# A change to a kernel

A Trainium2 kernel in raw Bass. Each change is traced through the code before it is run; then its result is given, and at the end why.

## The inputs

From the reference program:

~~~python
D_MODEL = 1024
BATCH = 1
SEQ = 512
DEPTH = 1
HEAD_DIM = 64
RWKV_WIDTH = D_MODEL // 2
RWKV_HEADS = RWKV_WIDTH // HEAD_DIM
DECAY_LORA = 64
ICLR_LORA = 64
RWKV_GN_EPS = 64e-5
NSA_WIDTH = D_MODEL // 4
NSA_HEADS = NSA_WIDTH // HEAD_DIM
N_BRANCH = 3
CMP_BLOCK = 32
CMP_STRIDE = 16
SEL_BLOCK = 64
SEL_TOPK = 16
WINDOW = 512
MEM_LEN = 256
MEM_WIDTH = D_MODEL // 4
MEM_HEADS = 4
MEM_HEAD_DIM = MEM_WIDTH // MEM_HEADS
MIX_WIDTH = RWKV_WIDTH + NSA_WIDTH + MEM_WIDTH
ROPE_THETA = 500000.0
ROPE_DIM = HEAD_DIM // 4
Q_BLOCK = 128
NORM_EPS = 1e-6
NEG_INF = -1e30
FORCE_SCORE = 1e4
RWKV_SIZES = (RWKV_WIDTH, RWKV_WIDTH, RWKV_WIDTH, RWKV_WIDTH, DECAY_LORA, ICLR_LORA)
NSA_SIZES = (NSA_WIDTH, NSA_WIDTH, NSA_HEADS * N_BRANCH) + (HEAD_DIM,) * 6
MEM_SIZES = (MEM_WIDTH, MEM_WIDTH)
RWKV_COLS = sum(RWKV_SIZES)
NSA_COLS = sum(NSA_SIZES)
MEM_COLS = sum(MEM_SIZES)
IN_COLS = RWKV_COLS + NSA_COLS + MEM_COLS
DEPTH_2 = 2
N_MIXERS = 2
N_HGRN_LAYERS = DEPTH_2 // 2
def setup_inputs(seed=0):
    out = dict(first_inputs(seed))
    for name, value in second_inputs(seed + 1).items():
        if name != "x":
            out[name + "_2"] = value
    return out
def setup_inputs(seed=0):
    import zlib
    import numpy as np
    out = dict(_drawn_inputs(seed))
    spreads = {}
    factors = {'rwkv_w_up': 8.0,
     'rwkv_k_k': 4.885,
     'rwkv_k_a': 3.099,
     'rwkv_ln_w': 4.143,
     'rwkv_ln_b': 8.0,
     'nsa_gate_b': 6.118,
     'nsa_out_g': 4.246,
     'mem_norm_g': 2.758,
     'mem_out_g': 4.009,
     'att_g_cq_2': 8.0,
     'att_w_iq_2': 3.383,
     'att_g_ik_2': 8.0,
     'att_b_ik_2': 8.0,
     'hgrn_lb_logits_2': 4.644,
     'hgrn_g_norm_2': 8.0}
    for name, (base, spread) in spreads.items():
        noise = np.random.default_rng([zlib.crc32(name.encode()), seed]).standard_normal(out[name].shape)
        drawn = base * np.exp(spread * noise) if base else spread * noise
        out[name] = jnp.asarray(drawn.astype(out[name].dtype))
    for name, factor in factors.items():
        out[name] = (out[name] * factor).astype(out[name].dtype)
    return out
~~~

## The kernel

This version passes the check below. Parts that the changes do not touch are left out, as marked.

~~~python
from contextlib import ExitStack
import numpy as np
import concourse.bass as bass
from concourse import mybir
F32 = mybir.dt.float32
F32R = mybir.dt.float32r
I32 = mybir.dt.int32
ALU = mybir.AluOpType
ACT = mybir.ActivationFunctionType
AX = mybir.AxisListType
P = 128
T = 512
QT = T // P
D = 1024
KT = D // P
HALVES = slice(0, 64), slice(64, P)
M = 256
HD = 64
# ... lines 19 to 23 left out
PN_Q, PN_G, PN_C, PN_S, PN_W, PM_Q, PM_G = 17, 19, 21, 22, 23, 24, 26
# ... lines 25 to 30 left out
    at, plan = 0, {}
# ... lines 32 to 48 left out
class Ctx:
# ... lines 50 to 52 left out
        self.bank = [ctx.enter_context(nc.psum_tensor(f"bank{i}", [P, T], F32)) for i in range(8)]
# ... lines 54 to 58 left out
    def sb(self, name, shape, dt=F32):
        return self.ctx.enter_context(self.nc.sbuf_tensor(name, shape, dt))
    def sem(self, name):
        self.stage_sems.append(self.nc.alloc_semaphore(name))
        return self.stage_sems[-1]
# ... lines 64 to 67 left out
    def load_slabs(self, sp, first, last):
        def load(n, i, j):
            s = n % RING
            if n >= RING:
                sp.wait_ge(self.slab_split, i * RING + (n - RING + 1))
# ... lines 73 to 92 left out
    def cast_slab(self, act, n, i=0):
# ... lines 94 to 96 left out
        act.activation(self.parts[:, self.place_of(n), 0, :, :], self.ring[:, n % RING, :, :], ACT.Copy).then_inc(self.slab_cast, 1)
# ... lines 98 to 107 left out
def product(pe, out, w, x, start, stop):
    pe.matmul(out, w[0], x[0], start=start, stop=False, skip_group_check=True)
    pe.matmul(out, w[0], x[1], start=False, stop=False, skip_group_check=True)
    return pe.matmul(out, w[1], x[0], start=False, stop=stop, skip_group_check=True)
def warm(c, pe, bank, n):
    for _ in range(n):
        pe.matmul(bank[:, 0:2 * P], con(c, "ident"), c.cst[:, 0:2, :], start=True, stop=True)
class TileParts:
    def __init__(self, c, tag, src, hi, lo):
        self.src, self.hi, self.lo = src, hi, lo
        self.cast, self.split = c.sem(f"{tag}_cast"), c.sem(f"{tag}_split")
    def scalar(self, act, k):
        act.activation(self.hi[:, k, :], self.src[:, k, :], ACT.Copy).then_inc(self.cast, 1)
    def vector(self, dve, k):
        dve.wait_ge(self.cast, k + 1)
        dve.tensor_tensor(self.lo[:, k, :], self.src[:, k, :], self.hi[:, k, :].bitcast(F32), ALU.subtract).then_inc(self.split, 1)
    def wait(self, pe, k):
        pe.wait_ge(self.split, k + 1)
    def tile(self, k):
        return self.hi[:, k, :], self.lo[:, k, :]
def first_pair(c, pe, slab, x):
    for u in range(2):
        c.slab_wait(pe, slab + u)
    for k in range(KT):
        x.wait(pe, k)
# ... lines 133 to 148 left out
class Chain:
    def __init__(self, eng, sem):
        self.eng, self.sem, self.n = eng, sem, 0
    def link(self, ins):
        self.n += 1
        ins.then_inc(self.sem, 1)
        self.eng.wait_ge(self.sem, self.n)
def alloc(c):
# ... lines 157 to 161 left out
    c.km = c.sb("km", [P, 2, M])
    c.vm = c.sb("vm", [P, 2, 4 * HD])
# ... lines 164 to 172 left out
    with ExitStack() as plain:
        c.h, c.y, c.big, c.work = (plain.enter_context(c.nc.sbuf_tensor(n, s, F32)) for n, s in shapes.items())
    c.hr, c.yr, c.bigr, c.workr = (c.sb(f"{n}_parts", s, F32R) for n, s in shapes.items())
    c.pcb = c.sin
    c.reset = c.cos
    c.maskf = c.big[:, 31, :]
# ... lines 179 to 184 left out
def wk(c, at, *shape):
    n = int(np.prod(shape))
    v = c.work[:, at:at + n]
    if len(shape) == 1:
        return v
    names = "abcd"[:len(shape)]
    return v.rearrange(f"p ({' '.join(names)}) -> p {' '.join(names)}", **dict(zip(names[1:], shape[1:])))
def wkr(c, at, *shape):
    n = int(np.prod(shape))
    names = "abcd"[:len(shape)]
    return c.workr[:, at:at + n].rearrange(f"p ({' '.join(names)}) -> p {' '.join(names)}", **dict(zip(names[1:], shape[1:])))
def parts_of(c, tag, src):
    return TileParts(c, tag, src, c.hr, c.yr)
def stage_in(c):
# ... lines 199 to 214 left out
    with nc.Block() as block:
        @block.sync
        def _(sp):
            for i in range(KT // 2):
                sp.dma_start(c.x[:, 2 * i:2 * i + 2, :], a["xt"][:, 2 * i:2 * i + 2, :]).then_inc(x_loaded[i], 16)
            c.load_slabs(sp, 0, n_mem + 4)
        @block.scalar
        def _(act):
# ... lines 223 to 247 left out
            act.activation(c.big[:, PR_WA, :], c.bank[0][:, :], ACT.Copy, scale=c.omu[:, PR_WA:PR_WA + 1]).then_inc(scaled, 1)
            act.wait_ge(stats, 1)
            act.activation(root_m, c.bank[6][:, 0:M], ACT.Sqrt, bias=c.eps[:, 0:1], scale=1.0 / D).then_inc(roots, 1)
# ... lines 251 to 267 left out
        def _(pool):
            for j, v in enumerate((EPS, 1e-5, 64e-5, float(np.pi / 2))):
                ins = pool.memset(c.eps[:, j:j + 1], v)
            ins.then_inc(consts, 1)
            norm.pool(pool)
            for k in range(KT):
                hp.vector(pool, k)
        @block.tensor
        def _(pe):
            pe.wait_ge(loaded, 16 * tables)
            norm.tensor(pe, x_loaded)
            def tile(u, i):
                c.slab_wait(pe, n_in + u, i)
                for k in range(KT):
                    mm = product(pe, c.bank[u][:, :], c.slab_parts(n_in + u, k), hp.tile(k), k == 0, k == KT - 1)
                mm.then_inc(c.slab_done, 1)
# ... lines 284 to 296 left out
            for j in range(2):
                c.slab_wait(pe, n_mem + j)
                pe.wait_ge(free[j], IN_TILES // RING)
                for k in range(KT):
                    mem.wait(pe, k)
# ... lines 302 to 323 left out
        def _(dve):
# ... lines 325 to 351 left out
            for t in range(PR_WA + 1, IN_TILES):
                c.split_slab(dve, n_in + t + PARTS)
                c.slab_done_wait(dve, n_in + t)
                dve.tensor_copy(c.big[:, t, :], c.bank[t % RING][:, :]).then_inc(free[t % RING], 1)
# ... lines 356 to 364 left out
CH = 64
# ... lines 366 to 376 left out
def stage_rwkv_prep(c):
    nc = c.nc
    v = rwkv_views(c)
    ar, bk, sig, cum, iclr, tmp = (v[n] for n in ("ar", "bk", "sig", "cum", "iclr", "tmp"))
# ... lines 381 to 386 left out
    with nc.Block() as block:
        @block.sync
        def _(sp):
            sp.dma_start(c.reset[:, :], c.a["reset"]).then_inc(reset_in, 16)
# ... lines 391 to 410 left out
        def _(pool):
            for m in range(4):
                pool.wait_ge(summed, m + 1)
                pool.tensor_tensor(c.h[:, 4 + m, :], cum[:, m, :], sig[:, m, :], ALU.subtract).then_inc(excl, 1)
            for m in range(4):
                pool.wait_ge(inc_out, 3 * m + 3)
                pool.tensor_tensor(ar[:, m, :, 1, :], r[:, m, :].rearrange("p (c s) -> p c s", s=CH),
                                   sig[:, m, :].rearrange("p (c s) -> p c s", s=CH), ALU.mult)
        @block.tensor
        def _(pe):
            for m in range(4):
                pe.wait_ge(sq_out, m + 1)
                pe.matmul(c.bank[4 + m][:, :], con(c, "blk"), c.h[:, m, :], start=True, stop=True).then_inc(norm_made, 1)
            pe.wait_ge(tanh, 1)
            for m in range(4):
                for j in range(2):
                    if m >= 2:
                        pe.wait_ge(up_out, 2 * (m - 2) + j + 1)
                    rows = slice(HD * j, HD * j + HD)
                    pe.matmul(c.bank[2 * (m % 2) + j][:, :], c.wup[rows, m * P:(m + 1) * P], wa[rows, 0, :],
                              start=True, stop=True).then_inc(up_made, 1)
            for m in range(4):
                pe.wait_ge(rk_out, m + 1)
                pe.matmul(c.bank[m][:, :], con(c, "blk"), iclr[:, m, :], start=True, stop=True).then_inc(rk_made, 1)
# ... lines 435 to 475 left out
def stage_rwkv_chunks(c):
# ... lines 477 to 494 left out
    out_at, turn, before, held = {}, {}, {}, {}
# ... lines 496 to 511 left out
    started, half = c.sem("rc_started"), c.sem("rc_state_half")
# ... lines 513 to 519 left out
    def heads(x, h):
# ... lines 521 to 526 left out
    with nc.Block() as block:
        @block.sync
        def _(sp):
            c.load_slabs(sp, PLAN["out"], PLAN["out"] + RING)
        @block.tensor
        def _(pe):
# ... lines 533 to 536 left out
            for key in steps:
# ... lines 538 to 541 left out
                if name in ("ga", "gb"):
                    for h in range(4):
                        rows = slice(0, HD) if name == "ga" else slice(HD, P)
# ... lines 545 to 547 left out
                elif name in ("ma", "mb"):
                    for h in range(4):
                        rows = slice(0, HD) if name == "ma" else slice(HD, P)
# ... lines 551 to 639 left out
        def _(act):
            dest = {"p1": "pa", "p1t": "pat", "p2": "pb", "p2t": "pbt", "p3t": "pat", "et": "et", "x": "pa", "x2t": "pbt"}
            for key in steps:
# ... lines 643 to 650 left out
                elif name == "vt":
                    act.activation(sv[ch % 3][HD:P, :], bank(key)[HD:P, :], ACT.Copy).then_inc(act_out, 1)
                elif name == "bt":
                    act.activation(bt[ch % 3], bank(key)[:, :], ACT.Copy).then_inc(act_out, 1)
                elif name == "uy":
                    act.activation(u[0:HD, :], bank(key)[0:HD, :], ACT.Copy).then_inc(act_out, 1)
                elif name == "y":
                    act.activation(ysb[HD:P, :], bank(key)[HD:P, :], ACT.Copy).then_inc(act_out, 1)
        @block.gpsimd
        def _(pool):
            h8 = lambda x: x[0:HD, :].rearrange("p (h t) -> p h t", h=8)
            mask = lambda n: con(c, n)[0:HD, 0:HD].unsqueeze(1).to_broadcast([HD, 8, HD])
            for s in range(NCH + 2):
                if s < NCH:
# ... lines 665 to 668 left out
                    pool.tensor_tensor(h8(b["du"]), q, mask("dmask_u"), ALU.mult).then_inc(pool_in, 1)
                    pool.tensor_tensor(h8(b["ou"]), q, mask("omask_u"), ALU.mult).then_inc(pool_in, 1)
                    pool.wait_ge(pool_in, 3 * s + 1)
                    pool.tensor_tensor(h8(b["r"]), h8(b["du"]), mask("ident"), ALU.add).then_inc(pool_in, 1)
# ... lines 673 to 679 left out
        def _(dve):
# ... lines 681 to 689 left out
            for key in steps:
# ... lines 691 to 695 left out
                if name in ("ga", "gb"):
                    odd = name == "gb"
                    ins = dve.tensor_tensor(gm[ch % 3][:, odd:8:2, :], bank(key)[:, :].rearrange("p (h t) -> p h t", h=4),
                                            con(c, "gmask").unsqueeze(1).to_broadcast([P, 4, P]), ALU.mult)
                elif name in ("ma", "mb"):
                    odd = name == "mb"
# ... lines 702 to 718 left out
                elif name == "st":
# ... lines 720 to 722 left out
                    else:
                        need(dve, "st", ch - 1)
                        dve.tensor_tensor(st, bank(key)[:, :], st, ALU.add).then_inc(half, 1)
                        dve.wait_ge(half, ch)
# ... lines 727 to 730 left out
class Unit:
    def __init__(self, q, k, keys, mask, vals, keep=None):
        self.q, self.k, self.keys, self.mask, self.vals, self.keep = q, k, keys, mask, vals, keep
        self.parts = [(j * P, min(P, keys - j * P)) for j in range((keys + P - 1) // P)]
class Attend:
# ... lines 736 to 738 left out
    def __init__(self, c, tag, units, at, group, finishes, fill=None, scale=HD ** -0.5):
        self.c, self.units, self.group, self.finishes, self.scale = c, units, group, finishes, scale
        self.fill = fill or {}
        sem = lambda n: c.sem(f"{tag}_{n}")
        self.scored, self.maxed, self.exped, self.kept = sem("scored"), sem("maxed"), sem("exped"), sem("kept")
# ... lines 744 to 747 left out
        n = len(units)
        self.low, self.den, self.inv = (wk(c, at + 9 * T, 3, 128)[:, i, 0:n] for i in range(3))
        self.kept_to = [sum(1 for u in units[:i + 1] if u.keep is not None) for i in range(n)]
        self.link = None
    def weights(self, i):
        return self.e[i % self.WEIGHTS][:, 0:self.units[i].keys]
    def wait_weights(self, eng, n):
        if self.units[n].keep is not None:
# ... lines 756 to 758 left out
    def tensor_turn(self, pe, n):
        c, units = self.c, self.units
        if n < len(units):
            u = units[n]
# ... lines 763 to 773 stand in the diff
            if i >= 3:
                pe.wait_ge(self.copied, i - 2)
            warm(c, pe, b, self.fill.get(i, 0))
            self.wait_weights(pe, i)
            for j, w in units[i].parts:
                mm = pe.transpose(b[0:w, j:j + P], self.weights(i)[:, j:j + w], con(c, "ident"))
            mm.then_inc(self.turned, 1)
        if 0 <= n - self.SUM < len(units):
            i = n - self.SUM
            u, g, at = units[i], i // self.group, i % self.group * HD
# ... lines 784 to 787 left out
            for x, (j, w) in enumerate(u.parts):
                for half in (0, HD):
                    mm = pe.matmul(out[half:half + HD, at:at + HD], self.t[i % self.TURNS][0:w, j + half:j + half + HD],
                                   u.vals[x], start=x == 0, stop=x == len(u.parts) - 1, skip_group_check=True)
            mm.then_inc(self.summed, 1)
    def scalar_turn(self, act, n):
        units = self.units
        if n < len(units):
# ... lines 796 to 799 left out
        if 0 <= n - self.TURN < len(units):
# ... lines 801 to 805 left out
            w, cols = parts[0][1], len(parts) * P
            act.activation(self.t[i % self.TURNS][0:w, 0:cols], self.c.bank[self.TURNED[i % 3]][0:w, 0:cols], ACT.Copy)\
               .then_inc(self.copied, 1)
    def vector_turn(self, dve, n):
        units = self.units
        if self.link is None:
            self.link = Chain(dve, self.chain)
        ch = self.link
        if n < len(units):
            u = units[n]
            dve.wait_ge(self.scored, n + 1)
            if n >= self.WEIGHTS:
                dve.wait_ge(self.turned, n - self.WEIGHTS + 1)
            dve.tensor_tensor_reduce(self.weights(n), self.c.bank[self.SCORES[n % 3]][:, 0:u.keys], u.mask, -self.scale, 3e38,
                                     ALU.add, ALU.min, self.low[:, n:n + 1]).then_inc(self.maxed, 1)
        if 0 <= n - 1 < len(units) and units[n - 1].keep is not None:
            e = self.weights(n - 1)
            dve.wait_ge(self.exped, n)
            dve.tensor_tensor_reduce(e, e, units[n - 1].keep, 1.0, 0.0, ALU.mult, ALU.add, self.den[:, n - 1:n]).then_inc(self.kept, 1)
        if 0 <= n - self.SUM < len(units) and (n - self.SUM + 1) % self.group == 0:
# ... lines 826 to 828 left out
            if units[i].keep is not None:
                ch.link(dve.tensor_scalar(den, den, 1e-30, None, ALU.max))
            ch.link(dve.reciprocal(inv, den))
            dve.wait_ge(self.summed, i + 1)
            pv = self.c.bank[self.OUT[g % 2]][:, 0:self.group * HD].rearrange("p (h d) -> p h d", d=HD)
            self.finishes[g](dve, ch, pv, inv).then_inc(self.finished, 1)
# ... lines 835 to 840 stand in the diff
    mean_made, centred, sq_out, var_made, root_out, scaled, affine, silu, ch_s = (c.sem(f"ro_{n}") for n in
        ("mean_made", "centred", "sq_out", "var_made", "root_out", "scaled", "affine", "silu", "chain"))
# ... lines 843 to 850 stand in the diff
    pairs = [(c.big[:, PN_Q, :], qr[:, 0, :], P), (c.big[:, PN_Q + 1, :], qr[:, 1, :], P),
             (c.big[0:HD, PN_S, :], ks[0:HD, :], HD), (c.big[0:HD, PN_W, :], kw[0:HD, :], HD)]
    with nc.Block() as block:
        @block.sync
        def _(sp):
            for dst, src in ((c.cos[:, :], a["cosn"]), (c.sin[:, :], a["sinn"]), (c.maskf[:, :], a["maskf"]),
                             (pos, a["cpos"]), (w1, a["cw1"]), (w2k[0:HD, :], a["cw2k"]), (w2v[0:HD, :], a["cw2v"]),
                             (wk(c, 6016, 2, QT, NC), a["cmask"])):
# ... lines 859 to 865 stand in the diff
            for m in range(4):
                pe.matmul(c.bank[m][:, :], con(c, "blk"), yt[:, m, :], start=True, stop=True).then_inc(mean_made, 1)
            for i, (src, _, n) in enumerate(pairs):
# ... lines 869 to 872 left out
            for i, t in enumerate((PN_S, PN_W)):
                pe.wait_ge(sind, i + 1)
                for q in range(QT):
                    mm = pe.transpose(c.bank[4 + i][:, q * P:(q + 1) * P], c.big[:, t, q * P:(q + 1) * P], con(c, "ident"))
# ... lines 877 to 879 left out
            for i in range(2):
                rows = slice(HD * i, HD * i + HD)
                for l in range(32):
                    mm = pe.matmul(c.bank[6 + i][0:HD, 0:NC], w1[rows, l, :], ub[rows, l, :], start=l == 0, stop=l == 31)
                mm.then_inc(h_made, 1)
            pe.wait_ge(h_out, 2)
            pe.matmul(c.bank[6][:, 64:64 + NC], w2k[0:HD, :], hc[0:HD, 0, :], start=True, stop=True).then_inc(kv_made, 1)
            pe.matmul(c.bank[7][0:NC, 64:128], hc[0:HD, 1, :], w2v[0:HD, :], start=True, stop=True).then_inc(kv_made, 1)
        @block.scalar
        def _(act):
            for g in (*range(PR_G, PR_G + 4), PN_G, PN_G + 1, PM_G, PM_G + 1):
                act.activation(c.big[:, g, :], c.big[:, g, :], ACT.Silu).then_inc(silu, 1)
# ... lines 892 to 897 left out
            for i, (t, v) in enumerate(((PN_S, vs), (PN_W, vw))):
                act.wait_ge(vt_made, i + 1)
                act.activation(v, c.bank[4 + i][:, :].rearrange("p (q d) -> p q d", q=QT)[:, :, HD:P], ACT.Copy)
            for m in range(4):
                act.wait_ge(scaled, m + 1)
                act.activation(yt[:, m, :], yt[:, m, :], ACT.Identity, bias=vec(c, "ln_b", m), scale=vec(c, "ln_w", m))\
                   .then_inc(affine, 1)
            for i in range(2):
# ... lines 906 to 916 stand in the diff
        @block.vector
        def _(dve):
            ch = Chain(dve, ch_s)
# ... lines 920 to 924 left out
            src = c.big[:, PN_C, :]
            for l0 in (0, 16):
                ins = dve.tensor_tensor(ub[:, l0:l0 + 16, :], src[:, l0:l0 + 16 * NC].rearrange("p (j l) -> p l j", l=16),
                                        pos[:, l0:l0 + 16].unsqueeze(2).to_broadcast([P, 16, NC]), ALU.add)
            ins.then_inc(ub_out, 1)
            for i, (_, dst, n) in enumerate(pairs):
                b = c.big[0:n, i, :]
                dve.wait_ge(rot, i + 1)
                dve.tensor_tensor(b, c.bank[4 + i][0:n, :], c.sin[0:n, :], ALU.mult).then_inc(sind, 1)
            for i, (_, dst, n) in enumerate(pairs):
                dve.wait_ge(sind, i + 1)
                dve.wait_ge(cosd, i + 1)
                dve.tensor_tensor(dst, dst, c.big[0:n, i, :], ALU.add).then_inc(roped, 1)
# ... lines 938 to 943 left out
            for m in range(4):
                dve.wait_ge(affine, m + 1)
                ch.link(dve.tensor_tensor(c.y[:, m, :], c.y[:, m, :], yt[:, m, :], ALU.add))
                dve.tensor_tensor(c.y[:, m, :], c.y[:, m, :], c.big[:, PR_G + m, :], ALU.mult)
def stage_nsa(c):
# ... lines 949 to 961 stand in the diff
    def gated(q, b):
        def finish(dve, ch, pv, inv):
# ... lines 964 to 967 left out
            ch.link(dve.tensor_tensor(tmp, pv, spread(g), ALU.mult))
            return dve.tensor_tensor(dst, dst, tmp, ALU.add)
# ... lines 970 to 972 left out
            return dve.tensor_tensor(out[:, q, 4:8, :], pv, spread(inv), ALU.mult)
        return finish
# ... lines 975 to 987 stand in the diff
    sq = wk(c, 8576, QT, 8 * HD)
    with nc.Block() as block:
        @block.sync
        def _(sp):
            pass
        @block.tensor
        def _(pe):
            for n in at.turns():
                at.tensor_turn(pe, n)
            for q in range(QT):
                pe.wait_ge(o_sem, 4 + q)
                for m in range(4):
                    mm = pe.transpose(c.bank[q][:, m * P:(m + 1) * P],
                                      out[:, q, 2 * m:2 * m + 2, :].rearrange("p h d -> p (h d)"), con(c, "ident"))
                mm.then_inc(turned, 1)
        @block.scalar
        def _(act):
            for n in at.turns():
                at.scalar_turn(act, n)
            act.wait_ge(o_sem, 2)
            act.activation(ssq, ssq, ACT.Sqrt, bias=c.eps[:, 0:1], scale=1.0 / HD).then_inc(root, 1)
# ... lines 1009 to 1037 left out
    def __init__(self, c, tag, squares, at, kind, g, b=None, eps=1):
        self.squares = squares
        self.c, self.kind, self.g, self.b, self.eps = c, kind, g, b, eps
        sem = lambda n: c.sem(f"{tag}_{n}")
# ... lines 1042 to 1065 left out
        one = con(c, "ones")[:, 0:1]
# ... lines 1067 to 1089 left out
    def scalar(self, act, ahead=None):
        c, st = self.c, self.st
        if ahead:
            for n in range(PARTS):
                c.cast_slab(act, ahead + n)
        act.wait_ge(self.root, 1)
        act.activation(st[:, 3, :], st[:, 2, :], ACT.Sqrt, bias=c.eps[:, self.eps:self.eps + 1]).then_inc(self.root, 1)
    def vector(self, dve, ahead=None):
        c, st = self.c, self.st
        ch = Chain(dve, self.chain)
# ... lines 1100 to 1117 left out
class Apply:
# ... lines 1119 to 1122 left out
    def vector(self, dve):
        c, n = self.c, self.n
        if n.kind == "rms":
            for k in range(KT):
                dve.scalar_tensor_tensor(c.x[:, k, :], c.x[:, k, :], vec(c, n.g[0], n.g[1] + k), c.bank[2][:, :],
                                         ALU.mult, ALU.mult).then_inc(self.normed, 1)
            return
        for k in range(KT + 1):
            if k < KT:
                dve.tensor_tensor(c.x[:, k, :], c.x[:, k, :], c.bank[2][:, :], ALU.mult).then_inc(self.scaled, 1)
            if k >= 1:
                dve.wait_ge(self.scaled, k)
                dve.tensor_tensor(c.x[:, k - 1, :], c.x[:, k - 1, :], c.bank[3][:, :], ALU.add).then_inc(self.normed, 1)
    def scalar(self, act):
        c, n = self.c, self.n
        for k in range(KT):
            act.wait_ge(self.normed, k + 1)
            if n.kind == "rms":
                act.activation(c.hr[:, k, :], c.x[:, k, :], ACT.Copy).then_inc(self.final, 1)
                continue
            affine = dict(bias=vec(c, n.b[0], n.b[1] + k), scale=vec(c, n.g[0], n.g[1] + k))
            if self.parts:
                act.activation(c.hr[:, k, :], c.x[:, k, :], ACT.Identity, **affine).then_inc(self.cast, 1)
                act.wait_ge(self.cast, k + 1)
            act.activation(c.x[:, k, :], c.x[:, k, :], ACT.Identity, **affine).then_inc(self.final, 1)
    def pool(self, pool):
        c = self.c
        for k in range(KT):
            pool.wait_ge(self.final, k + 1)
            pool.tensor_tensor(c.yr[:, k, :], c.x[:, k, :], c.hr[:, k, :].bitcast(F32), ALU.subtract).then_inc(self.split, 1)
    def wait(self, pe, k):
        pe.wait_ge(self.split, k + 1)
    def tile(self, k):
        return self.c.hr[:, k, :], self.c.yr[:, k, :]
# ... lines 1157 to 1162 left out
def stage_project(c, tag, slab, alpha, norm, next_parts, src=None):
# ... lines 1164 to 1173 left out
    with nc.Block() as block:
        @block.sync
        def _(sp):
            c.load_slabs(sp, slab + RING, slab + KT + RING)
        @block.tensor
        def _(pe):
            for m in range(KT):
                c.slab_wait(pe, slab + m)
                for k in range(KT):
                    if m == 0:
                        yp.wait(pe, k)
                    mm = product(pe, c.bank[m][:, :], c.slab_parts(slab + m, k), yp.tile(k), k == 0, k == KT - 1)
                mm.then_inc(c.slab_done, 1)
            norm.tensor(pe, added)
        @block.scalar
        def _(act):
            open_dense(c, yp, slab, act=act)
            for m in range(KT):
                if m + PARTS < KT:
                    c.cast_slab(act, slab + m + PARTS)
                norm.scalar_square(act, added, m)
            norm.scalar(act, after())
            c.parts = here
        @block.gpsimd
        def _(pool):
            norm.pool(pool)
        @block.vector
        def _(dve):
            open_dense(c, yp, slab, dve=dve)
            for m in range(KT):
                if m + PARTS < KT:
                    c.split_slab(dve, slab + m + PARTS)
                c.slab_done_wait(dve, slab + m)
                dve.scalar_tensor_tensor(c.x[:, m, :], c.x[:, m, :], alpha, c.bank[m][:, :], ALU.mult, ALU.add).then_inc(added, 1)
                norm.vector_add(dve, added, m)
            norm.vector(dve, after())
def stage_ffn(c, layer):
# ... lines 1211 to 1215 left out
    xp = Apply(c, f"{tag}x")
# ... lines 1217 to 1230 left out
    with nc.Block() as block:
        @block.sync
        def _(sp):
            c.load_slabs(sp, gu + RING, last)
        @block.tensor
        def _(pe):
# ... lines 1237 to 1242 left out
            xp.wait_banks(pe)
# ... lines 1244 to 1263 left out
        def _(act):
            xp.scalar(act)
            with act.Fori(0, FT // 2) as i:
                for u in range(2):
                    c.slab_done_wait(act, gu + 2 * u, i)
                    c.cast_slab(act, gu + 2 * u + PARTS, i)
                    act.activation(silu[:, u, :], c.bank[2 * u][:, :], ACT.Silu).then_inc(silu_out, 1)
                    c.cast_slab(act, gu + 2 * u + 1 + PARTS, i)
                    act.wait_ge(prod_out, i * 2 + (u + 1))
                    act.activation(hid[:, i * 2 + u, :], prod[:, u, :], ACT.Copy).then_inc(cast_out, 1)
            for s in range(FT):
                if s + PARTS < FT:
                    c.cast_slab(act, dn + s + PARTS)
                if s in down_end:
                    norm.scalar_square(act, added, down_end.index(s))
            norm.scalar(act, after())
            c.place_parts(*ffn_parts(c))
        @block.gpsimd
        def _(pool):
            xp.pool(pool)
            norm.pool(pool)
# ... lines 1285 to 1311 left out
def stage_store(c, out):
    stored = c.sem("stored")
    x = Apply(c, "st", parts=False)
    with c.nc.Block() as block:
        @block.sync
        def _(sp):
            for k in range(KT):
                sp.wait_ge(x.final, k + 1)
                sp.dma_start(out[:, k, :], c.x[:, k, :]).then_inc(stored, 16)
            sp.wait_ge(stored, KT * 16)
        @block.scalar
        def _(act):
            x.scalar(act)
        @block.vector
        def _(dve):
            x.vector(dve)
IH = 8
TOPK = T // 4
CODY = (6.28125, float(2 * np.pi - 6.28125))
UQ_BANK = (2, 3, 0, 1)
ROUND = 12582912.0
# ... lines 1333 to 1339 stand in the diff
    v["wi"] = wk(c, 15800, QT, IH)
    return v
def stage_dsa_in(c):
    nc, a = c.nc, c.a
    v = dsa_views(c)
    n0, nu = PLAN["att"], PLAN["uq"]
    sem = lambda n: c.sem(f"di_{n}")
    loaded, tab, sins, free, chain, chain_a = sem("loaded"), sem("tab"), sem("sins"), sem("free"), sem("chain"), sem("chain_a")
# ... lines 1348 to 1353 stand in the diff
    tmp = wk(c, 5 * T, 4, T)
    raw = wk(c, 9 * T, 4, T)
    sinq = wk(c, 13 * T, 3, T)
# ... lines 1357 to 1359 left out
    kdst = wk(c, 20 * T, T)
    c.place_parts(*dsa_parts(c))
    xp = Apply(c, "dx")
    cqp = TileParts(c, "di_cq", v["cq"], c.bigr[:, 28:30, :], c.bigr[:, 30:32, :])
    with nc.Block() as block:
        @block.sync
        def _(sp):
            sp.dma_start(posi, a["pos"].to_broadcast([P, T])).then_inc(loaded, 16)
# ... lines 1368 to 1376 stand in the diff
            first_pair(c, pe, n0, xp)
            xp.wait_banks(pe)
            for t in range(2, ATT_TILES):
# ... lines 1380 to 1385 left out
                for k in range(KT):
                    mm = product(pe, c.bank[t][:, :], c.slab_parts(n0 + t, k), xp.tile(k), k == 0, k == KT - 1)
                mm.then_inc(c.slab_done, 1)
            pe.wait_ge(loaded, 32)
            for q in range(QT):
                for k in range(KT):
                    for half in HALVES:
                        mm = pe.matmul(c.bank[5][half, IH * q:IH * q + IH], c.x[:, k, q * P:(q + 1) * P][:, half], wwi[:, k, :],
# ... lines 1394 to 1407 left out
            for n in range(UQ_TILES + 2):
                if n < UQ_TILES:
# ... lines 1410 to 1417 left out
                    for k in range(2):
                        if n == 0:
                            cqp.wait(pe, k)
                        mm = product(pe, c.bank[UQ_BANK[n % 4]][:, :], c.slab_parts(s, 2 * (n % 4) + k),
                                     cqp.tile(k), k == 0, k == 1)
# ... lines 1423 to 1433 left out
        def _(act):
            xp.scalar(act)
            for t in range(2):
                c.slab_done_wait(act, n0 + t)
                c.cast_slab(act, n0 + t + PARTS)
                act.activation(v["cq"][:, t, :], c.bank[t][:, :], ACT.Copy).then_inc(root_out, 1)
# ... lines 1440 to 1446 left out
            act.activation(tmp[:, 0, :], c.bank[6][:, :], ACT.Sqrt, bias=c.eps[:, 0:1], scale=1.0 / 256).then_inc(root_out, 1)
            for t, dst in ((2, v["k"]), (3, v["v"])):
                c.slab_done_wait(act, n0 + t)
                act.activation(dst, c.bank[t][:, :], ACT.Copy).then_inc(raw_out, 1)
            c.cast_slab(act, nu)
            for k in range(2):
                act.wait_ge(normed, k + 1)
                cqp.scalar(act, k)
            c.slab_done_wait(act, n0 + 4)
            c.cast_slab(act, nu + 1)
            act.activation(v["ki"], c.bank[4][:, :], ACT.Copy).then_inc(raw_out, 1)
# ... lines 1458 to 1460 left out
            act.activation(v["vt"], c.bank[1][:, :].rearrange("p (q d) -> p q d", q=QT), ACT.Copy).then_inc(misc, 1)
            act.wait_ge(sq_made, 5)
            act.activation(tmp[:, 1, :], c.bank[7][:, :], ACT.Sqrt, bias=c.eps[:, 1:2], scale=1.0 / P).then_inc(root_out, 1)
            act.wait_ge(kin_s, 1)
            act.activation(v["ki"], v["ki"], ACT.Identity, bias=vec(c, "b_ik"), scale=vec(c, "g_ik")).then_inc(kin, 1)
            for n in range(UQ_TILES):
# ... lines 1467 to 1474 left out
                    c.cast_slab(act, nu + n // 4 + PARTS)
                act.activation(raw[:, n % 4, :], c.bank[UQ_BANK[n % 4]][:, :], ACT.Copy).then_inc(q_out, 1)
# ... lines 1477 to 1482 stand in the diff
            pool.wait_ge(sins, 4)
            pool.wait_ge(kin, 1)
            pool.tensor_tensor(wk(c, 21 * T, T), v["ki"], cosi, ALU.mult).then_inc(cosd, 1)
            for n in range(UQ_TILES):
                pool.wait_ge(q_out, n + 1)
                dst = v["q"][:, n, :] if n < 8 else v["qi"][:, n - 8, :]
                pool.tensor_tensor(dst, raw[:, n % 4, :], c.cos[:, :] if n < 8 else cosi, ALU.mult).then_inc(cosd, 1)
        @block.vector
        def _(dve):
            ch = Chain(dve, chain)
            xp.vector(dve)
            dve.wait_ge(loaded, 32)
            for i, (co, si, inv) in enumerate(tables):
# ... lines 1496 to 1507 left out
            ch.link(dve.reciprocal(tmp[:, 0, :], tmp[:, 0, :]))
            for k in range(2):
                dve.scalar_tensor_tensor(v["cq"][:, k, :], v["cq"][:, k, :], vec(c, "g_cq", k), tmp[:, 0, :], ALU.mult, ALU.mult)\
# ... lines 1511 to 1520 left out
            dve.tensor_tensor(v["ki"], v["ki"], tmp[:, 1, :], ALU.mult).then_inc(kin_s, 1)
# ... lines 1522 to 1525 left out
            dve.tensor_tensor(kdst, kdst, tmp[:, 2, :], ALU.add).then_inc(kroped, 1)
            dve.wait_ge(sq_made, 6)
            ch.link(dve.tensor_tensor(tmp[:, 3, :], c.bank[6][:, :], sini, ALU.mult))
            dve.wait_ge(cosd, 2)
            dve.tensor_tensor(v["ki"], wk(c, 21 * T, T), tmp[:, 3, :], ALU.add)
# ... lines 1531 to 1542 left out
def stage_dsa(c):
    nc = c.nc
    v = dsa_views(c)
    sem = lambda n: c.sem(f"ix_{n}")
    made, relu_out, taken, chain = sem("made"), sem("relu_out"), sem("taken"), sem("chain")
    relu = wk(c, 0, 3, T)
    score = wk(c, 3 * T, 3, T)
    best = wk(c, 6 * T, 8)
    late = (1, 2, 3)
# ... lines 1552 to 1559 stand in the diff
            return dve.tensor_tensor(out[:, q, 8 * kvh:8 * kvh + 8, :], pv, inv.unsqueeze(2).to_broadcast([P, 8, HD]), ALU.mult)
        return finish
# ... lines 1562 to 1571 stand in the diff
    at = Attend(c, "da", units, 8 * T, 8, finishes, fill)
    with nc.Block() as block:
        @block.tensor
        def _(pe):
            for n, (q, h) in enumerate(items):
                if n >= 4:
                    pe.wait_ge(relu_out, n - 3)
# ... lines 1579 to 1586 stand in the diff
            for q in range(QT):
                for m in range(8):
                    mm = pe.transpose(c.bank[2 * q + m // 4][:, m % 4 * P:(m % 4 + 1) * P],
# ... lines 1590 to 1593 left out
        def _(act):
            for n, (q, h) in enumerate(items):
                act.wait_ge(made, n + 1)
# ... lines 1597 to 1614 stand in the diff
            for n, (q, h) in enumerate(items):
                w = (q + 1) * P
                s, r, g = score[:, q - 1, 0:w], relu[:, n % 3, 0:w], v["wi"][:, q, h:h + 1]
# ... lines 1618 to 1624 left out
            for q in range(1, QT):
                tail = score[:, q - 1, q * P:(q + 1) * P]
                ch.link(dve.tensor_tensor(tail, tail, con(c, "causal"), ALU.add))
            ch.link(dve.tensor_copy(v["mask"][:, 0, 0:P], con(c, "causal")))
            def pick(n):
                if n < len(late) * TOPK // 8:
# ... lines 1631 to 1635 left out
                    if n % (TOPK // 8) == TOPK // 8 - 1:
                        ch.link(dve.tensor_scalar(v["mask"][:, q, 0:w], s, -2e38, -1e30, ALU.is_gt, ALU.mult))
# ... lines 1638 to 1651 left out
def stage_hgrn(c):
    nc = c.nc
    n0 = PLAN["hg"]
    sem = lambda n: c.sem(f"hg_{n}")
# ... lines 1656 to 1661 left out
    two = lambda at: [wk(c, at + T * i, T) for i in range(2)]
    b, eb, qe, ke, qc, vt, kt, at, sq = (two(2 * T * i) for i in range(9))
# ... lines 1664 to 1675 left out
    xp = Apply(c, "hx")
    def by_sub(x, i):
        return x[:, :, i, :].rearrange("p a (e s) -> p a e s", e=2)[:, :, :, 0:SUB * (i + 1)]
    with nc.Block() as block:
        @block.sync
        def _(sp):
            sp.dma_start(c.cos[:, :], c.a["reset"]).then_inc(c.reset_in, 16)
            c.load_slabs(sp, n0 + RING, n0 + HG_TILES + RING)
            sp.wait_ge(c.reset_in, 16)
        @block.tensor
        def _(pe):
# ... lines 1687 to 1717 left out
            def update(h):
# ... lines 1719 to 1722 left out
                for ch in (0, 2, 4, 6, 1, 3, 5):
                    rows = slice(CH * (ch % 2), CH * (ch % 2) + CH)
                    cols = slice(ch // 2 * P, ch // 2 * P + P)
# ... lines 1726 to 1749 left out
            xp.wait_banks(pe)
# ... lines 1751 to 1778 left out
        def _(act):
# ... lines 1780 to 1788 left out
            for s in range(HG + 1):
# ... lines 1790 to 1794 left out
                if s >= 1:
                    act.wait_ge(vt_made, s)
                    act.activation(vt[(s - 1) % 2], vt_bank[:, :], ACT.Copy).then_inc(v_out, 1)
                    act.wait_ge(kt_made, s)
                    act.activation(kt[(s - 1) % 2], kt_bank[:, :], ACT.Copy).then_inc(kt_out, 1)
# ... lines 1800 to 1833 left out
        def _(pool):
            xp.pool(pool)
            pool.memset(diff[:, :, :, :], -1e4).then_inc(clear, 1)
            for h in range(HG):
                pool.wait_ge(ln_out, h + 1)
                pool.tensor_scalar(fg[h % 2], fg[h % 2], -1.0, 1.0, ALU.mult, ALU.add).then_inc(k_out, 1)
                pool.wait_ge(exp_out, 4 * h + 2)
                pool.wait_ge(k_out, h + 1)
                pool.tensor_tensor(ke[h % 2], ke[h % 2], fg[h % 2], ALU.mult).then_inc(ke_out, 1)
                pool.wait_ge(exp_out, 4 * h + 3)
                pool.wait_ge(tile_out, 4 * h + 3)
                pool.tensor_tensor(qc[h % 2], qc[h % 2], q[h % 2], ALU.mult).then_inc(qc_out, 1)
                if h >= 2:
                    pool.wait_ge(o_made, h - 1)
                pool.tensor_tensor(qe[h % 2], eb[h % 2], q[h % 2], ALU.mult).then_inc(qe_out, 1)
# ... lines 1849 to 2008 left out
    same = (r[:, None] // 16 == r[None, :] // 16)
# ... lines 2010 to 2086 left out
~~~

## The check

Each version is built for the chip and then run in the instruction-level simulator with its race detector on. The run must end, and the outputs must be finite and agree with the reference within bounds. A version can fail by a data race, a semaphore race, a deadlock, NaN or inf, wrong values, a read of memory that it has not written, or a refusal by the build. The simulator fills memory that was never written with NaN and refuses most reads of bytes that still belong to an earlier tile.

## Change 1, to the kernel above

~~~diff
--- before.py
+++ after.py
@@ -763,11 +763,7 @@
             if n >= 3:
                 pe.wait_ge(self.maxed, n - 2)
             scores = c.bank[self.SCORES[n % 3]][:, 0:u.keys]
-            if isinstance(u.q, tuple):
-                mm = product(pe, scores, u.q, u.k, True, True)
-            else:
-                mm = pe.matmul(scores, u.q, u.k, start=True, stop=True)
-            mm.then_inc(self.scored, 1)
+            pe.matmul(scores, u.q, u.k, start=True, stop=True).then_inc(self.scored, 1)
         if 0 <= n - self.TURN < len(units):
             i = n - self.TURN
             b = c.bank[self.TURNED[i % 3]]
@@ -835,6 +831,8 @@
     def turns(self):
         return range(len(self.units) + self.SUM)
 NC = (T - 32) // 16 + 1
+def nsa_padded(c):
+    return wk(c, 14592, 2, 2, M), wk(c, 13568, 2, T)
 def stage_middle(c):
     nc, a = c.nc, c.a
     yt = wk(c, 8192, 4, T)
@@ -843,8 +841,10 @@
     qr, ks, kw = wk(c, 0, 2, T), wk(c, 1024, T), wk(c, 1536, T)
     vs, vw = wk(c, 2048, QT, HD), wk(c, 2304, QT, HD)
     w1, ub, pos = wk(c, 2560, 32, HD), wk(c, 4608, 32, NC), wk(c, 5632, 32)
-    w2k, w2v, hc = wk(c, 5664, P), wk(c, 5792, HD), wk(c, 5856, 2, NC)
-    kc, vc = wk(c, 5920, NC), wk(c, 5952, HD)
+    w2k, w2v, hc = wk(c, 5664, P), wk(c, 5792, HD), wk(c, 12000, 2, NC)
+    kc, vc = wk(c, 5856, 2, NC), wk(c, 5952, HD)
+    km, odd = nsa_padded(c)
+    padded = c.sem("np_padded")
     loaded, rot, cosd, sind, roped, dup, vt_made = (c.sem(f"np_{n}") for n in
         ("loaded", "rot", "cosd", "sind", "roped", "dup", "vt_made"))
     ub_out, h_made, h_out, kv_made = (c.sem(f"np_{n}") for n in ("ub_out", "h_made", "h_out", "kv_made"))
@@ -859,7 +859,7 @@
                 sp.dma_start(dst, src).then_inc(loaded, 16)
             for i, x in enumerate((ks, kw)):
                 sp.wait_ge(roped, 3 + i)
-                sp.dma_start(x[HD:P, :], x[0:HD, :]).then_inc(dup, 16)
+                sp.dma_start(odd[HD:P, i, :], x[0:HD, :]).then_inc(dup, 16)
             sp.wait_ge(dup, 32)
         @block.tensor
         def _(pe):
@@ -906,11 +906,21 @@
                 act.wait_ge(h_made, i + 1)
                 act.activation(hc[0:HD, i, :], c.bank[6 + i][0:HD, 0:NC], ACT.Silu).then_inc(h_out, 1)
             act.wait_ge(kv_made, 1)
-            act.activation(kc, c.bank[6][:, 64:64 + NC], ACT.Copy)
+            act.wait_ge(padded, 1)
+            for i, half in enumerate(HALVES):
+                act.activation(kc[half, i, :], c.bank[6][half, 64:64 + NC], ACT.Copy)
             act.wait_ge(kv_made, 2)
             act.activation(vc[0:NC, :], c.bank[7][0:NC, 64:128], ACT.Copy)
         @block.gpsimd
         def _(pool):
+            ch = Chain(pool, padded)
+            ch.link(pool.memset(kc, 0.0))
+            for x in (ks, kw):
+                ch.link(pool.memset(x[HD:P, :], 0.0))
+            ch.link(pool.memset(odd[0:HD, :, :], 0.0))
+            for i, half in enumerate(HALVES):
+                ch.link(pool.memset(km[HALVES[1 - i], i, :, :], 0.0))
+                ch.link(pool.tensor_copy(km[half, i, :, :], c.km[half, :, :]))
             pool.wait_ge(loaded, 16 * 8)
             for i, (src, dst, n) in enumerate(pairs):
                 pool.tensor_tensor(dst, src, c.cos[0:n, :], ALU.mult).then_inc(cosd, 1)
@@ -949,13 +959,14 @@
     nc, a = c.nc, c.a
     qr, ks, kw = wk(c, 0, 2, T), wk(c, 1024, T), wk(c, 1536, T)
     vs, vw = wk(c, 2048, QT, HD), wk(c, 2304, QT, HD)
-    kc, vc = wk(c, 5920, NC), wk(c, 5952, HD)
+    kc, vc = wk(c, 5856, 2, NC), wk(c, 5952, HD)
+    km, odd = nsa_padded(c)
     cmask = wk(c, 6016, 2, QT, NC)
     out = wk(c, 6272, QT, 8, HD)
     coef, ssq, o_sem, sq_sem, root, turned = wk(c, 8320, P), wk(c, 8448, QT * 8), *(c.sem(f"na_{n}") for n in
                                                                                      ("o", "sq", "root", "o_turned"))
     y_out = c.sem("na_y_out")
-    tmp = wk(c, 8576 + 10 * T, 4, HD)
+    tmp = wk(c, 15616, 4, HD)
     units, finishes = [], []
     def spread(x):
         return x.unsqueeze(2).to_broadcast([P, 4, HD])
@@ -975,13 +986,13 @@
     for q in range(QT):
         cols, keys = slice(q * P, (q + 1) * P), (q + 1) * P
         causal = c.maskf[:, (QT - 1 - q) * P:T]
-        heads = [(slice(HD * (h % 2), HD * (h % 2) + HD), h // 2) for h in range(4)]
-        units += [Unit(c.big[r, PN_Q + m, cols], kc[r, :], NC, cmask[:, 0, q, :], [vc[0:NC, :]], keep=cmask[:, 1, q, :])
-                  for r, m in heads]
-        units += [Unit(qr[r, m, cols], ks[r, 0:keys], keys, causal, [vs[:, j, :] for j in range(q + 1)]) for r, m in heads]
-        units += [Unit(c.big[r, PM_Q + m, cols], c.km[r, m, :], M, c.maskf[:, 0:M],
-                       [c.vm[:, j, h * HD:(h + 1) * HD] for j in range(2)]) for h, (r, m) in enumerate(heads)]
-        units += [Unit(qr[r, m, cols], kw[r, 0:keys], keys, causal, [vw[:, j, :] for j in range(q + 1)]) for r, m in heads]
+        sel, win = ((x[:, 0:keys], odd[:, i, 0:keys]) for i, x in enumerate((ks, kw)))
+        units += [Unit(c.big[:, PN_Q + h // 2, cols], kc[:, h % 2, :], NC, cmask[:, 0, q, :], [vc[0:NC, :]], keep=cmask[:, 1, q, :])
+                  for h in range(4)]
+        units += [Unit(qr[:, h // 2, cols], sel[h % 2], keys, causal, [vs[:, j, :] for j in range(q + 1)]) for h in range(4)]
+        units += [Unit(c.big[:, PM_Q + h // 2, cols], km[:, h % 2, h // 2, :], M, c.maskf[:, 0:M],
+                       [c.vm[:, j, h * HD:(h + 1) * HD] for j in range(2)]) for h in range(4)]
+        units += [Unit(qr[:, h // 2, cols], win[h % 2], keys, causal, [vw[:, j, :] for j in range(q + 1)]) for h in range(4)]
         finishes += [gated(q, 0), gated(q, 1), plain(q), gated(q, 2)]
     fill = {n: 12 if n == 0 else 1 for n in range(len(units))}
     at = Attend(c, "na", units, 8576, 4, finishes, fill)
@@ -1333,7 +1344,7 @@
 def dsa_views(c):
     v = {}
     v["q"], v["qi"] = c.big[:, 0:8, :], c.big[:, 8:16, :]
-    v["kv"] = c.big[:, 16:18, :]
+    v["kv"] = (c.big[:, 16:18, :], c.big[:, 19:21, :])
     v["ki"], v["cq"], v["k"], v["v"] = c.big[:, 18, :], c.big[:, 19:21, :], c.big[:, 21, :], c.big[:, 22, :]
     v["vt"] = c.big[:, 23, :].rearrange("p (q d) -> p q d", q=QT)
     v["mask"] = c.big[:, 24:28, :]
@@ -1348,6 +1359,7 @@
     raw_out, sq_made, sq_out, root_out, normed, kin = (sem(n) for n in ("raw_out", "sq_made", "sq_out", "root_out", "normed", "kin"))
     q_made, q_out, rot_made, cosd, roped, dup, misc, wi_made = (sem(n) for n in
         ("q_made", "q_out", "rot_made", "cosd", "roped", "dup", "misc", "wi_made"))
+    zeroed = sem("zeroed")
     kroped, misc2, kin_c, kin_s = sem("kroped"), sem("misc2"), sem("kin_centred"), sem("kin_scaled")
     cosi, sini = wk(c, 0, T), wk(c, T, T)
     ang, posi = wk(c, 2 * T, 2, T), c.work[:, 4 * T:5 * T].bitcast(I32)
@@ -1368,9 +1380,10 @@
             sp.dma_start(wwi, a["wwi"]).then_inc(loaded, 16)
             c.load_slabs(sp, n0 + RING, nu + 4 + RING)
             sp.wait_ge(kroped, 1)
+            sp.wait_ge(zeroed, 2)
             for j in range(2):
-                for half in range(2):
-                    sp.dma_start(v["kv"][HD * half:HD * half + HD, j, :], kdst[HD * j:HD * j + HD, :]).then_inc(dup, 16)
+                for i, half in enumerate(HALVES):
+                    sp.dma_start(v["kv"][i][half, j, :], kdst[HALVES[j], :]).then_inc(dup, 16)
             sp.wait_ge(dup, 64)
         @block.tensor
         def _(pe):
@@ -1477,6 +1490,11 @@
         @block.gpsimd
         def _(pool):
             xp.pool(pool)
+            ch = Chain(pool, zeroed)
+            xp.wait(pool, KT - 1)
+            ch.link(pool.memset(v["kv"][0][HALVES[1], :, :], 0.0))
+            cqp.wait(pool, 1)
+            ch.link(pool.memset(v["kv"][1][HALVES[0], :, :], 0.0))
             pool.wait_ge(sins, 2)
             pool.wait_ge(raw_out, 1)
             pool.tensor_tensor(kdst, v["k"], c.cos[:, :], ALU.mult).then_inc(cosd, 1)
@@ -1552,8 +1570,6 @@
     items = [(q, h) for q in late for h in range(IH)]
     out = c.h[:, :, :].rearrange("p a b -> p (a b)").rearrange("p (q h d) -> p q h d", q=QT, d=HD)
     turned = c.sem("da_o_turned")
-    qp = TileParts(c, "da_q", v["q"], wkr(c, 18 * T, 8, T), c.yr)
-    kvp = TileParts(c, "da_kv", v["kv"], wkr(c, 26 * T, 2, T), wkr(c, 28 * T, 2, T))
     units, finishes = [], []
     def plain(q, kvh):
         def finish(dve, ch, pv, inv):
@@ -1562,10 +1578,8 @@
     for q in (0, *late):
         keys = (q + 1) * P
         for h in range(16):
-            rows = slice(HD * (h % 2), HD * (h % 2) + HD)
             kvh = h // 8
-            units.append(Unit(tuple(t[rows, q * P:keys] for t in qp.tile(h // 2)), tuple(t[rows, 0:keys] for t in kvp.tile(kvh)),
-                              keys, v["mask"][:, q, 0:keys],
+            units.append(Unit(v["q"][:, h // 2, q * P:keys], v["kv"][h % 2][:, kvh, 0:keys], keys, v["mask"][:, q, 0:keys],
                               [v["vt"][:, j, kvh * HD:(kvh + 1) * HD] for j in range(q + 1)]))
         finishes += [plain(q, 0), plain(q, 1)]
     fill = {n: 1 if n > 16 else 2 for n in range(4, len(units))} | {3: 10, 16: 6}
@@ -1579,8 +1593,6 @@
                 pe.matmul(c.bank[n % 4][:, 0:(q + 1) * P], v["qi"][:, h, q * P:(q + 1) * P], v["ki"][:, 0:(q + 1) * P],
                           start=True, stop=True).then_inc(made, 1)
             pe.wait_ge(relu_out, len(items))
-            qp.wait(pe, 7)
-            kvp.wait(pe, 1)
             for n in at.turns():
                 at.tensor_turn(pe, n)
             pe.wait_ge(at.finished, len(finishes))
@@ -1597,18 +1609,8 @@
                 if n >= 3:
                     act.wait_ge(taken, n - 2)
                 act.activation(relu[:, n % 3, 0:(q + 1) * P], c.bank[n % 4][:, 0:(q + 1) * P], ACT.Relu).then_inc(relu_out, 1)
-                if n < 8:
-                    qp.scalar(act, n)
-                elif n < 10:
-                    kvp.scalar(act, n - 8)
             for n in at.turns():
                 at.scalar_turn(act, n)
-        @block.gpsimd
-        def _(pool):
-            for k in range(8):
-                qp.vector(pool, k)
-            for k in range(2):
-                kvp.vector(pool, k)
         @block.vector
         def _(dve):
             ch = Chain(dve, chain)
~~~

### Trace

1. Hunks in order, facts only.
 - `tensor_turn`: the tuple branch goes; one fp32 matmul increments `scored`.
 - `nsa_padded`: `km` at work 14592..15616, `odd` at 13568..14592.
 - `stage_middle` views: `hc` moves to 12000..12062, `kc` becomes `[P,2,31]` at 5856..5918; new semaphore `padded`.
 - sync: the duplicate DMA goes to `odd[HD:P, i, :]`.
 - scalar: waits `padded` 1, then makes two half copies into `kc`.
 - gpsimd: eight chained memsets and copies.
 - `stage_nsa`: same views, `tmp` at 15616..15872, units on full 128 rows.
 - `dsa_views`: `kv` is a pair, big 16:18 and big 19:21 (the latter is also `cq`).
 - `stage_dsa_in`: semaphore `zeroed`, DMA targets, two Pool memsets.
 - `stage_dsa`: `qp`, `kvp`, their waits, casts and Pool block go; units on full rows.

2. Tuple branch. Could a caller still pass a tuple? `Attend` is built as "na" and "da"; both new unit lists pass plain views. `scored` still rises by one per unit. Closed.

3. Work map in `stage_middle`. `w2v` ends at 5792+64 = 5856; `kc` takes 62 words to 5918; `vc` starts at 5952 and `cmask` at 6016. `hc` at 12000 lies above `yt`, which ends at 8192+2048 = 10240. `odd` is 1024 words and ends at 14592, where `km` begins; `km` ends at 15616. No printed view of this stage overlaps them. Any inline scratch in left-out lines cannot be seen.

4. Work map in `stage_nsa`. `Attend` starts at 8576; its last printed views are at 8576+4608 = 13184, 384 words, ending at 13568, where `odd` begins. Does the old `tmp` (13696) now fall in `odd`? Yes, and that is why it moves: 15616+256 = 15872. `out` is 6272..8320, `coef` 8320, `ssq` 8448..8480, `sq` 8576..10624. Does 15872 fit in `c.work`? Its shape is left out; passing `wi` reaches 15800+32 = 15832, and 15872 is 31·512, the next whole multiple of T. Nothing printed contradicts it.

5. `padded` by hand. `Chain.link` increments and waits on the issuing engine: 1 after `kc`, 2 and 3 after `ks` and `kw` upper rows, 4 after `odd` lower rows, then 5 and 6 for i=0, 7 and 8 for i=1. ScalarE needs only 1, which is the `kc` memset's completion, so its two copies come after the zeros. Only Pool increments, one at a time, so no other increment can meet the wait. The Trainium skill's GPSIMD page warns that consecutive Pool instructions are no barrier between cores; here each one waits on its semaphore. Pool waits for no other engine in these eight, so no cycle arises.

6. Who writes every byte of `kc`? The matmul `pe.matmul(c.bank[6][:, 64:64 + NC], w2k[0:HD, :], ...)` has 128 output rows, since `w2k` is `[.., P]`. `kc[half, i, :]` takes rows 0:64 for i=0 and 64:128 for i=1; the other halves keep zero. ScalarE reading PSUM is legal. The `hc` writes no longer meet `kc`, since `hc` moved.

7. `ks`, `kw`, `odd`. Rows 0:64 of `ks` come from the rope add; rows 64:128 are memset. `odd` rows 0:64 are memset, rows 64:128 come by DMA after `sp.wait_ge(roped, 3 + i)`, and `sp.wait_ge(dup, 32)` covers both. The memsets and the DMA touch different partitions, so order between them is not needed. `sel, win = (...)` unpacks a two-item generator at once with the current `keys`: q=0 gives 128, q=3 gives 512. Indices `h % 2` and `h // 2` match the old `(r, m)`.

8. `km`. i=0: zero rows 64:128, copy rows 0:64 of `c.km`; i=1 the reverse. Both sides are `[64,2,256]`, in SBUF, so Pool may touch them. `c.km` is a separate allocation with its contents from an earlier stage. Reader `km[:, h % 2, h // 2, :]` is `[128,256]`. All bytes are written before the block ends.

9. Does the added contraction change values or bring NaN? The other 64 rows multiply the neighbouring head of q, which is finite and written (`qr` full rows through `pairs`, big PN_Q and PM_Q full tiles), by exact zeros. The sum is unchanged. K is 128 and N at most 512: one bank.

10. `kv` in `stage_dsa_in`. Is big 19:21 still `cq` when Pool clears it? `cqp.wait(pool, 1)` needs `split` 2, so both subtractions, which read `cq` and wait for the ScalarE casts, have finished. The square statistics feed `tmp[:, 0]`, on which `normed` and so the casts depend. The PE reads `cqp` from bigr 28:32, not from 19:21. No later printed use of `cq` exists.

11. Big 16:18 upper rows: `xp.wait(pool, KT - 1)` means split 8, counted by Pool itself, then the memset. The passing code let the DMA fill 16:18 during the same block, with parts still live for the `uq` slabs; no printed tile view overlaps 16:18.

12. DMAs: `kroped` 1, then `zeroed` 2. j=0,1 by i=0,1 gives four transfers, 64 counts, equal to `sp.wait_ge(dup, 64)`. Even copy gets rows 0:64, odd copy rows 64:128; the zeros fill the rest. `kdst[HALVES[j], :]` equals the old slice. The write over `cq` rows 64:128 is ordered by `zeroed` 2, which follows `cqp` split 2.

13. Can Pool's new wait on `cqp` close a cycle? Pool now holds back `cosd` 1 until `cqp.split` 2. Pool's whole printed body calls no `cqp.vector`, so another engine does it, likely VectorE. The call is in a left-out range. ScalarE's `cqp.scalar` needs only `normed`, which comes from lines before `kin_s`; nothing printed there needs `cosd`. VectorE's first printed need for `cosd` is the add into `kdst`, after ten left-out lines directly following `normed`. If the call stood after that add, Pool and VectorE would block each other; its position cannot be read. The casts stand in ScalarE directly after the `nu` slab cast and before `ki`, while the lines after the `ki` add must hold the rope loop. The call before `kin_s` fits that order. This stays the one open point.

14. `stage_dsa`. Removed waits `qp.wait(pe, 7)` and `kvp.wait(pe, 1)` go with the removed producers, and no other printed waiter on those semaphores remains. `relu_out` and `taken` counts are untouched. PE reads `v["q"][:, h // 2, q * P:keys]`, 128 columns, written in the previous block; `kv[h % 2][:, kvh, 0:keys]` is fully written by memset plus DMA. fp32 in place of three-part products loses no accuracy. `c.yr` is simply free now.

15. Weighing. Space does not grow, every padded byte has a writer ordered before its reader, and counts agree. The riskiest new access is the Pool memset over `cq`, closed by `cqp.wait(pool, 1)`; the same wait carries the remaining deadlock risk through the unseen place of `cqp.vector`. The forecast is a pass.

Verdict before the run: it passes the check (chance of passing: 83 in 100).

### Result

The version passed the check. It also gave the right result on a Trainium2 chip.

## Why change 1 passed

A near version failed with a data race:

~~~text
RaceCondition: Serialization hazard (Pool instruction with Q7 core 4 writing SBUF partitions 64-79 then Pool instruction with Q7 core 0 writing SBUF partitions 64-79): the earlier instruction is Pool instruction #85 and engine Pool is only synchronized with Pool instructions through #84 when the current instruction issues; two Q7 cores both reading, or both writing, the same 16 SBUF partitions at the same time can corrupt data and hang the Pool engine (seen on trn2 hardware). Make the Pool engine wait for the earlier instruction's completion before it issues the current one.
Earlier instruction:
[cut]
~~~

From that version to this one:

~~~diff
--- before.py
+++ after.py
@@ -914,11 +914,12 @@
         @block.gpsimd
         def _(pool):
-            pool.memset(kc, 0.0)
+            ch = Chain(pool, padded)
+            ch.link(pool.memset(kc, 0.0))
             for x in (ks, kw):
-                pool.memset(x[HD:P, :], 0.0)
-            pool.memset(odd[0:HD, :, :], 0.0)
+                ch.link(pool.memset(x[HD:P, :], 0.0))
+            ch.link(pool.memset(odd[0:HD, :, :], 0.0))
             for i, half in enumerate(HALVES):
-                pool.memset(km[HALVES[1 - i], i, :, :], 0.0)
-                pool.tensor_copy(km[half, i, :, :], c.km[half, :, :]).then_inc(padded, i)
+                ch.link(pool.memset(km[HALVES[1 - i], i, :, :], 0.0))
+                ch.link(pool.tensor_copy(km[half, i, :, :], c.km[half, :, :]))
             pool.wait_ge(loaded, 16 * 8)
             for i, (src, dst, n) in enumerate(pairs):
@@ -1490,7 +1491,9 @@
         def _(pool):
             xp.pool(pool)
-            pool.memset(v["kv"][0][HALVES[1], :, :], 0.0).then_inc(zeroed, 1)
+            ch = Chain(pool, zeroed)
+            xp.wait(pool, KT - 1)
+            ch.link(pool.memset(v["kv"][0][HALVES[1], :, :], 0.0))
             cqp.wait(pool, 1)
-            pool.memset(v["kv"][1][HALVES[0], :, :], 0.0).then_inc(zeroed, 1)
+            ch.link(pool.memset(v["kv"][1][HALVES[0], :, :], 0.0))
             pool.wait_ge(sins, 2)
             pool.wait_ge(raw_out, 1)
~~~

The riskiest spot is Pool work whose operands start at different partitions. `pool.memset(kc, 0.0)` starts at 0 over 128 rows, so core 4 writes partitions 64-79. `pool.memset(x[HD:P, :], 0.0)` starts at 64, so core 0 writes 64-79. The bytes differ, but the partitions are shared.

The deciding rule comes from the message: cores are counted from the operand's start, and two Q7 cores may not both read or both write the same 16 partitions without a completion wait. The GPSIMD page states the related missing barrier, for stale reads.

`ch.link(...)` keeps this version right: each instruction increments `padded`, and Pool waits for it before issuing the next. The near version dropped these links; its message (core 4, then core 0, partitions 64-79) fits `kc` then `ks`, likely, since no buffer is named. `odd[0:HD]` and the upper-row operands span 64 partitions, so they use only cores 0-3 and cannot be the earlier, core-4 side.

The same pattern stands in `stage_dsa_in`: the last full-height `xp.pool` subtraction, then `v["kv"][0][HALVES[1], :, :]`. There `xp.wait(pool, KT - 1)` waits for split 8, that subtraction's completion. Whether this pair alone would be reported: not run.

The trace in hindsight. Step 5 decided it: it cites the missing barrier between Q7 cores and closes it with the link's wait. It never names the write-write pair with shifted core numbers, and step 11 reads `xp.wait(pool, KT - 1)` without that purpose. Step 15 names the memset over `cq` as riskiest; the near run points to the Pool pairs instead.

Step 13 is false in "after ten left-out lines directly following `normed`": the add into `kdst` follows ten left-out lines, the printed `kin_s` line, then four more, fourteen in all. Its place for `cqp.vector` is a guess over left-out lines; the pass settles in the simulator that no deadlock arises. Step 4's size of `c.work` was also left out; the build accepted it.

To carry over. When Pool instructions with operands at different start partitions are added, count the Q7 cores from each start and check that a completion wait or a drain stands between any two in which different cores write, or different cores read, the same 16 partitions, even at different bytes.
